# A change to a kernel

A Trainium2 kernel in Tile. Each change is traced through the code before it is run; then its result is given, and at the end why.

## The inputs

From the reference program:

~~~python
D_MODEL = 1024
BATCH = 1
SEQ = 4096
DEPTH = 1
DEC_BATCH = 1
DEC_SEQ = 1024
PAST_LEN = 128
N_MEM = 256
HEAD_DIM = 64
D_HY = 384
N_ATT_HEADS = 6
D_ATT = N_ATT_HEADS * HEAD_DIM
N_MEM_HEADS = 4
D_MEM = N_MEM_HEADS * HEAD_DIM
D_MIX = D_HY + D_ATT + D_MEM
D_IN = 3 * D_HY + 3 * D_ATT + D_MEM + D_MIX
FILTER_BANDS = 16
FILTER_EMB = 1 + 2 * FILTER_BANDS
FILTER_HIDDEN = 64
DECAY_TARGET = 1e-2
FAST_DECAY_PCT = 0.3
SLOW_DECAY_PCT = 1.5
DILATED_CONFIGS = ((128, 1), (512, 4), (2048, 16))
N_BUCKETS = 32
MAX_DISTANCE = 1024
RMS_EPS = 1e-6
NEG_INF = -1e30
kernel_name = 'hymba_hyena_dilated_memxattn_encoder'
_drawn_inputs = setup_inputs
def setup_inputs(seed: int = 0) -> dict:
    key = jax.random.key(seed)
    ks = jax.random.split(key, 24)
    f32 = jnp.float32
    nrm = lambda k, shape, s: jax.random.normal(k, shape, f32) * s
    gain = lambda k, shape: 1.0 + 0.02 * jax.random.normal(k, shape, f32)
    return {
        'x_prompt': jax.random.normal(ks[0], (BATCH, SEQ, D_MODEL), f32),
        'x_sample': jax.random.normal(ks[1], (DEC_BATCH, DEC_SEQ, D_MODEL), f32),
        'mem_prompt': jax.random.normal(ks[2], (BATCH, N_MEM, D_MODEL), f32),
        'mem_sample': jax.random.normal(ks[3], (DEC_BATCH, N_MEM, D_MODEL), f32),
        'norm_in': gain(ks[4], (DEPTH, D_MODEL)),
        'w_in': nrm(ks[5], (DEPTH, D_MODEL, D_IN), D_MODEL ** -0.5),
        'hy_conv_w': nrm(ks[6], (DEPTH, 3, 3 * D_HY), 3 ** -0.5),
        'hy_conv_b': nrm(ks[7], (DEPTH, 3 * D_HY), 0.02),
        'hy_filt_w1': nrm(ks[8], (DEPTH, FILTER_EMB, FILTER_HIDDEN), FILTER_EMB ** -0.5),
        'hy_filt_b1': nrm(ks[9], (DEPTH, FILTER_HIDDEN), 0.02),
        'hy_filt_freq': gain(ks[10], (DEPTH, FILTER_HIDDEN)),
        'hy_filt_w2': nrm(ks[11], (DEPTH, FILTER_HIDDEN, FILTER_HIDDEN), FILTER_HIDDEN ** -0.5),
        'hy_filt_b2': nrm(ks[12], (DEPTH, FILTER_HIDDEN), 0.02),
        'hy_filt_w3': nrm(ks[13], (DEPTH, FILTER_HIDDEN, 2 * D_HY), FILTER_HIDDEN ** -0.5),
        'hy_skip': nrm(ks[14], (DEPTH, D_HY), 1.0),
        'att_q_norm': gain(ks[15], (DEPTH, HEAD_DIM)),
        'att_k_norm': gain(ks[16], (DEPTH, HEAD_DIM)),
        'mem_norm': gain(ks[17], (DEPTH, D_MODEL)),
        'w_mem_kv': nrm(ks[18], (DEPTH, D_MODEL, 2 * D_MEM), D_MODEL ** -0.5),
        'mem_q_norm': gain(ks[19], (DEPTH, HEAD_DIM)),
        'mem_k_norm': gain(ks[20], (DEPTH, HEAD_DIM)),
        'w_out': nrm(ks[21], (DEPTH, D_MIX, D_MODEL), D_MIX ** -0.5),
        'rel_bias': nrm(ks[22], (N_BUCKETS, N_ATT_HEADS), 0.1),
    }
def setup_inputs(seed=0):
    import zlib
    import numpy as np
    out = dict(_drawn_inputs(seed))
    spreads = {}
    factors = {'norm_in': 3.165,
     'hy_conv_b': 3.739,
     'hy_filt_b1': 4.713,
     'hy_filt_freq': 6.913,
     'hy_filt_b2': 4.14,
     'att_q_norm': 49.01,
     'att_k_norm': 38.614,
     'mem_norm': 21.779,
     'mem_q_norm': 22.235,
     'mem_k_norm': 22.53,
     'rel_bias': 64.0}
    for name, (base, spread) in spreads.items():
        noise = np.random.default_rng([zlib.crc32(name.encode()), seed]).standard_normal(out[name].shape)
        drawn = base * np.exp(spread * noise) if base else spread * noise
        out[name] = __import__('jax').numpy.asarray(drawn.astype(out[name].dtype))
    for name, factor in factors.items():
        out[name] = (out[name] * factor).astype(out[name].dtype)
    return out
~~~

## The kernel

This version passes the check below. Parts that the changes do not touch are left out, as marked.

~~~python
import math
from contextlib import ExitStack
import numpy as np
import concourse.bass as bass
import concourse.tile as tile
from concourse import mybir
from concourse._compat import with_exitstack
from concourse.bass_isa import ReduceOp
from concourse.masks import make_identity
F32 = mybir.dt.float32
F32R = mybir.dt.float32r
F16 = mybir.dt.float16
I32 = mybir.dt.int32
AF = mybir.ActivationFunctionType
ALU = mybir.AluOpType
AX = mybir.AxisListType
PSUM = bass.MemoryType.PSUM
DRAM = bass.MemoryType.DRAM
P = 128
DM = 1024
KC = DM // P
DH = 384
H = 6
HM = 4
E = 64
NMEM = 256
EPS = 1e-6
NEG = -1e30
CONFIGS = ((128, 1), (512, 4), (2048, 16))
C_QH, C_QL, C_MQ, C_K = 0, 768, 1152, 1664
ROW = C_K + 768
E1 = E + 1
VH = H * E1
VW = VH + DH
YW = VH + H
N1 = 128
TWO_PI = 2.0 * math.pi
MAGIC = 12582912.0
def _split16(a):
    a = np.asarray(a, np.float64)
    hi = a.astype(np.float16)
    lo = (a - hi.astype(np.float64)).astype(np.float16)
    return hi, lo
def shape_constants(L):
    f32 = np.float32
    N = 2 * L
    NB = N // N1
# ... lines 48 to 59 left out
    def w_of(k1):
        ph = -TWO_PI * ((np.outer(n2, k2) / NB) % 1.0 + ((n2[:, None] * k1) % N) / N)
        return np.cos(ph), np.sin(ph)
    def real_of(k1):
        wr, wi = w_of(k1)
        return np.block([[wr, wi], [-wi, wr]]), np.block([[wr.T, -wi.T], [wi.T, wr.T]]) * 0.5
    q = P // (2 * NB)
    G = -(-K1 // q)
# ... lines 68 to 94 left out
def common_constants():
# ... lines 96 to 108 left out
    c["delta"] = np.ascontiguousarray(np.tile(np.abs(lin)[None, :], (P, 1)))
# ... lines 110 to 120 left out
    c["mask"] = np.tile(np.where(np.abs(rel) <= 64, 0.0, NEG).astype(np.float32)[None], (H, 1))
# ... lines 122 to 124 left out
IDLE_F, K_F, C_FFN = 50000, 2.6, 1800
K_C, IDLE_1, IDLE_2, IDLE_3, IDLE_M = 1.35, (34000, 28000), (9000, 16000), 18000, 60000
K_A, IDLE_A, GATE_IDLE = 0.77, 35000, 15000
LAG_I, WS_BUFS = 7, 6
MIX, K_Q = 0.3, 0.77
AHEAD = 2
GP = 6000000
PREP_AT = 0, 2, 4, 6
def weave(tc, *streams):
    live = [[g, 0.0, p] for g, p in streams]
    while live:
        s = min(live, key=lambda v: v[1])
        tc.cur_priority = s[2]
        try:
            s[1] += next(s[0])
        except StopIteration:
            live.remove(s)
        s[2] = tc.cur_priority
def scaled(gen, k):
    for cost in gen:
        yield cost * (k() if callable(k) else k)
def pipe(n, *stages):
    for t in range(n + max(lag for lag, _ in stages)):
        for lag, stage in stages:
            if 0 <= t - lag < n:
                yield from stage(t - lag)
class Layer:
    def __init__(self, ctx, tc, x, out, seqs):
        self.tc, self.nc = tc, tc.nc
        self.x, self.out, self.seqs = x, out, seqs
        self.const = ctx.enter_context(tc.tile_pool(name="const", bufs=1))
        self.dram = ctx.enter_context(tc.tile_pool(name="dram", bufs=1, space=DRAM))
        self.hts, self.rows, self.vrows = {}, {}, {}
        self.yc, self.ym, self.gt = {}, {}, {}
        self.s_d, self.x0_d, self.as_d, self.bs, self.cv = {}, {}, {}, {}, {}
        self.kmT, self.vm, self.rn = {}, {}, {}
    def ld(self, out, in_):
        self.nc.sync.dma_start(out=out, in_=in_)
    def st(self, out, in_):
        self.nc.sync.dma_start(out=out, in_=in_)
    def rsqrt(self, pool, v, n, tag):
        nc = self.nc
        y = pool.tile([P, n], F32, tag=tag + "y", name="rs_y")
        t = pool.tile([P, n], F32, tag=tag + "t", name="rs_t")
        nc.vector.reciprocal(t, v)
        nc.scalar.activation(out=y, in_=t, func=AF.Sqrt)
        nc.vector.tensor_tensor(out=t, in0=y, in1=y, op=ALU.mult)
        nc.vector.scalar_tensor_tensor(out=t, in0=t, scalar=-0.5, in1=v, op0=ALU.mult, op1=ALU.mult)
        nc.vector.scalar_tensor_tensor(out=y, in0=t, scalar=1.5, in1=y, op0=ALU.add, op1=ALU.mult)
        return y
    def pow2(self, out, m):
        self.nc.vector.tensor_single_scalar(
            out=out.bitcast(I32), in_=m.bitcast(I32), scalar=0x7F800000, op=ALU.bitwise_and
        )
    def wsplit(self, pool, parts, S, gain=None, tag="ws", bufs=3):
        nc = self.nc
        n = len(parts)
        ws = []
        a = pool.tile([P, 4, 4], F32, tag=tag + "a", name="wsa", bufs=2)
        for j, (src, _, _) in enumerate(parts):
            w = pool.tile([P, KC, P], F32, tag=tag, name="ws", bufs=bufs)
            self.ld(w, src)
            if gain is not None:
                nc.gpsimd.tensor_tensor(out=w, in0=w, in1=gain.unsqueeze(2).to_broadcast([P, KC, P]), op=ALU.mult)
            nc.vector.tensor_reduce(
                out=a[:, 0, j:j + 1], in_=w, axis=AX.XY, op=ALU.max, apply_absolute_value=True
            )
            ws.append(w)
        nc.gpsimd.partition_all_reduce(a[:, 1, :n], a[:, 0, :n], P, ReduceOp.max)
        nc.vector.tensor_scalar_max(a[:, 1, :n], a[:, 1, :n], 1e-30)
        self.pow2(a[:, 2, :n], a[:, 1, :n])
        nc.vector.tensor_scalar_mul(S, a[:, 2, :n], 1.0 / 16.0)
        nc.vector.reciprocal(a[:, 3, :n], S)
        for j, (_, dhi, dlo) in enumerate(parts):
            w = ws[j]
            nc.scalar.activation(out=dhi, in_=w, func=AF.Identity, scale=a[:, 3, j:j + 1])
            for k in range(0, KC, 4):
                nc.vector.scalar_tensor_tensor(
                    out=dlo[:, k:k + 4], in0=w[:, k:k + 4], scalar=a[:, 3, j:j + 1], in1=dhi[:, k:k + 4],
                    op0=ALU.mult, op1=ALU.subtract,
                )
    def wparts(self, src, cols, dst):
        return [
            (src[:, c:c + P].rearrange("(k p) n -> p k n", p=P), dst[:, :, 0, d * P:(d + 1) * P],
             dst[:, :, 1, d * P:(d + 1) * P])
            for d, c in cols
        ]
    def mm3(self, out, lh, ll, rh, rl, n, pick_l, pick_r, cols=512):
        nc = self.nc
        for k in range(n):
            nc.tensor.matmul(out, pick_l(lh, k), pick_r(rh, k), start=(k == 0), stop=False)
            nc.tensor.matmul(out, pick_l(lh, k), pick_r(rl, k), start=False, stop=False)
            nc.tensor.matmul(out, pick_l(ll, k), pick_r(rh, k), start=False, stop=(k == n - 1))
            yield 3 * 0.425 * cols
    def setup(self):
        nc, c, x = self.nc, self.const, self.x
        self.ident = c.tile([P, P], F32, name="ident")
        make_identity(nc, self.ident)
        self.ident16 = c.tile([P, P], F16, name="ident16")
        nc.vector.tensor_copy(self.ident16, self.ident)
        self.ones = c.tile([P, P], F32, name="ones")
        nc.vector.memset(self.ones, 1.0)
        self.g_in = c.tile([P, KC], F32, name="g_in")
        self.ld(self.g_in, x["norm_in"][0].rearrange("(k p) -> p k", p=P))
        self.cinv = {}
        for i, (off, L) in enumerate(self.seqs):
            self.kmT[i] = c.tile([P, 2 * HM, NMEM], F16, name=f"kmT{i}")
            self.vm[i] = c.tile([P, 2, HM * E1 + HM * E], F16, name=f"vm{i}")
            self.rows[i] = self.dram.tile([L, ROW], F16, name=f"rows{i}")
            self.vrows[i] = self.dram.tile([L, VW], F16, name=f"vrows{i}")
            self.s_d[i] = self.dram.tile([3, P, L], F32, name=f"s_d{i}")
            self.x0_d[i] = self.dram.tile([3, P, L], F32, name=f"x0_d{i}")
            self.cv[i] = self.dram.tile([3, P, L], F32, name=f"cv{i}")
            NB = 2 * L // N1
            G = -(-65 // (P // (2 * NB)))
            self.as_d[i] = self.dram.tile([P, NB, 768], F16, name=f"as_d{i}")
            self.as_d[i, "k"] = self.dram.tile([P, NB, 768], F16, name=f"as_k{i}")
            self.bs[i] = self.dram.tile([P, G, 768], F16, name=f"bs{i}")
            self.yc[i] = [self.dram.tile([L, YW], F32, name=f"yc{i}_{j}") for j in range(3)]
            self.ym[i] = self.dram.tile([L, 256], F32, name=f"ym{i}")
            self.gt[i] = [self.dram.tile([P, KC, 512], F32, name=f"gt{i}_{b}") for b in range(L // 512)]
            for b in range(L // 512):
                self.hts[i, b] = self.dram.tile([P, 4, 16, P], F16, name=f"hts{i}_{b}")
    def setup_late(self):
        nc, c, x = self.nc, self.const, self.x
        self.g_mem = c.tile([P, KC], F32, name="g_mem")
        self.ld(self.g_mem, x["mem_norm"][0].rearrange("(k p) -> p k", p=P))
        self.S_v = c.tile([P, H], F32, name="S_v")
        self.S_mem = c.tile([P, 4], F32, name="S_mem")
        gains = c.tile([P, 4, E], F32, name="gains")
        for i, nm in enumerate(("att_q_norm", "att_k_norm", "mem_q_norm", "mem_k_norm")):
            self.ld(gains[:, i], x[nm][0].partition_broadcast(P))
        self.gk = c.tile([P, 2, E], F32, name="gk")
        nc.vector.tensor_tensor(out=self.gk, in0=gains[:, 0:4:2], in1=gains[:, 1:4:2], op=ALU.mult)
        a = c.tile([P, 2, 4], F32, name="gsc")
        for i in range(2):
            nc.vector.tensor_reduce(
                out=a[:, i, 0:1], in_=self.gk[:, i], axis=AX.X, op=ALU.max, apply_absolute_value=True
            )
        nc.vector.tensor_scalar_max(a[:, :, 0:1], a[:, :, 0:1], 1e-30)
        self.pow2(a[:, :, 1:2], a[:, :, 0:1])
        nc.vector.reciprocal(a[:, :, 2:3], a[:, :, 1:2])
        for i in range(2):
            nc.vector.tensor_scalar_mul(self.gk[:, i], self.gk[:, i], a[:, i, 2:3])
        self.lsc = c.tile([P, 2, 3], F32, name="lsc")
        nc.vector.tensor_scalar_mul(self.lsc[:, :, 0:1], a[:, :, 1:2], E ** -0.5)
        nc.vector.tensor_scalar_mul(self.lsc[:, :, 1:2], a[:, :, 2:3], E ** 0.5)
        nc.vector.tensor_scalar_mul(self.lsc[:, :, 2:3], a[:, :, 1:2], -(E ** -0.5))
        self.dft = c.tile([P, 4, P], F16, name="dft")
        self.ld(self.dft, x["dft"].rearrange("p (a b) -> p a b", a=4))
        for i in range(len(self.seqs)):
            self.cinv[i] = c.tile([P, 2, 64], F16, name=f"cinv{i}")
            self.ld(self.cinv[i], x[f"cinv{i}"].rearrange("p (a b) -> p a b", a=2))
    def norm_rows(self, pool, srcs, batch):
        nc = self.nc
        xts = []
        for src in srcs:
            xts.append(pool.tile([P, DM], F32, tag="xt", name="xt", bufs=4))
            self.ld(xts[-1], src)
        for t0 in range(0, len(srcs), batch):
            v = pool.tile([P, batch], F32, tag=f"nv{batch}", name="nv", bufs=2)
            xns = []
            for t in range(batch):
                xn = pool.tile([P, DM], F32, tag="xn", name="xn", bufs=4)
                nc.scalar.activation(out=xn, in_=xts[t0 + t], func=AF.Square, accum_out=v[:, t:t + 1])
                xns.append(xn.bitcast(F16))
            nc.vector.tensor_scalar(out=v, in0=v, scalar1=1.0 / DM, scalar2=EPS, op0=ALU.mult, op1=ALU.add)
            r = self.rsqrt(pool, v, batch, f"n{batch}")
            for t, xn in enumerate(xns):
                xt = xts[t0 + t]
                nc.scalar.activation(out=xn[:, :DM], in_=xt, func=AF.Identity, scale=r[:, t:t + 1])
                nc.vector.scalar_tensor_tensor(
                    out=xn[:, DM:], in0=xt, scalar=r[:, t:t + 1], in1=xn[:, :DM], op0=ALU.mult, op1=ALU.subtract
                )
                yield xn
    def prep_block(self, pool, i, b, hT, batch):
        srcs = [self.x[f"x{i}"][t * P:(t + 1) * P, :] for t in range(4 * b, 4 * b + 4)]
        for t, xn in enumerate(self.norm_rows(pool, srcs, batch)):
            self.nc.sync.dma_start_transpose(out=hT[:, t], in_=xn)
            if t == 3:
                self.st(self.hts[i, b], hT)
            yield
    def qkv_weights(self, pool, wpool):
        nc = self.nc
        self.hA = [pool.tile([P, 16, P], F16, tag=f"r{j}", name=f"hA{j}", bufs=1) for j in range(3)]
        self.wA = [
            pool.tile([P, KC, 2, w], F16, tag=f"w{j}", name=f"wA{j}", bufs=1) for j, w in enumerate((512, 512, 384))
        ]
        self.mem23 = pool
        win = self.x["w_in"][0]
        src_cols = (
            [1152 + P * j for j in range(3)] + [2304 + P * j for j in range(2)]
            + [1536 + P * j for j in range(3)] + [1920 + P * j for j in range(3)]
        )
        S = self.const.tile([P, 11], F32, name="S_w")
        self.S2 = self.const.tile([P, 16], F32, name="S2")
        self.Sr = Sr = self.const.tile([P, 16], F32, name="Sr")
        for js, wA in zip(((0, 1, 2, 3), (4, 5, 6, 7), (8, 9, 10)), self.wA):
            parts = self.wparts(win, [(d, src_cols[j]) for d, j in enumerate(js)], wA)
            self.wsplit(wpool, parts, S[:, js[0]:js[-1] + 1], self.g_in, bufs=4)
            for j in js:
                dst = Sr[:, 2 * j:2 * j + 2] if j < 8 else self.S_v[:, 2 * j - 16:2 * j - 14]
                nc.vector.tensor_copy(dst, S[:, j:j + 1].to_broadcast([P, 2]))
        nc.vector.scalar_tensor_tensor(out=self.S2, in0=Sr, scalar=1.0 / E, in1=Sr, op0=ALU.mult, op1=ALU.mult)
    def qkv(self, pool, ps, extra):
        nc = self.nc
        S2, Sr = self.S2, self.Sr
        tiles = [(i, b) for i, (off, L) in enumerate(self.seqs) for b in range(L // P)]
        starts = (0, 512, 1024)
        zss, hs = {}, {}
        def load(n):
            i, b = tiles[n]
            hs[n] = self.hA[n % 3]
            self.ld(hs[n], self.hts[i, b // 4][:, b % 4])
        def products(n, gi):
            c0, wA = starts[gi], self.wA[gi]
            w, h = wA.shape[3], hs[n]
            if gi == 0:
                if n + 1 < len(tiles):
                    load(n + 1)
                zss[n] = pool.tile([P, 1024], F32, tag="zs", name="zs", bufs=2)
            z = ps.tile([P, 512], F32, tag="d", name="z", bufs=2)
            yield from self.mm3(
                z[:, :w], 0, 1, 0, 1, KC, lambda a, k: h[:, KC * a + k, :], lambda a, k: wA[:, k, a, :], w
            )
            if c0 < 1024:
                nc.scalar.activation(out=zss[n][:, c0:c0 + w], in_=z[:, :w], func=AF.Copy)
            else:
                self.v_rows(pool, tiles[n], z)
            if gi == 1:
                self.qk_rows(pool, tiles[n], zss.pop(n))
        load(0)
        end = len(tiles) - 2
        for n in range(end):
            if n >= len(tiles) // 2:
                self.tc.cur_priority += 100000
                next(extra, None)
                self.tc.cur_priority -= 100000
            for gi in range(3):
                yield from products(n, gi)
            self.row_done(tiles[n])
        for gi in range(3):
            for n in range(end, len(tiles)):
                yield from products(n, gi)
            self.gate_fetch(gi)
        for t in tiles[end:]:
            self.row_done(t)
    def row_done(self, t):
        if (t[1] + 1) * P == self.seqs[t[0]][1]:
            self.done.add(t[0])
    def v_rows(self, pool, t, zv):
        nc = self.nc
        i, b = t
        vr = pool.tile([P, VW], F16, tag="vr", name="vr", bufs=2)
        vh = vr[:, :VH].rearrange("p (h e) -> p h e", e=E + 1)
        vz = zv[:, :DH].rearrange("p (h e) -> p h e", e=E)
        nc.gpsimd.memset(vh[:, :, E:E + 1], 1.0)
        nc.scalar.activation(out=vh[:, :, 0:E], in_=vz, func=AF.Copy)
        nc.vector.tensor_tensor(
            out=vr[:, VH:].rearrange("p (h e) -> p h e", e=E), in0=vz, in1=vh[:, :, 0:E], op=ALU.subtract
        )
        self.st(self.vrows[i][b * P:(b + 1) * P, :], vr)
    def qk_rows(self, pool, t, zs):
        nc = self.nc
        i, b = t
        S2, Sr = self.S2, self.Sr
        sq = pool.tile([P, 1024], F32, tag="sq", name="sq", bufs=1)
        nc.gpsimd.tensor_tensor(out=sq, in0=zs, in1=zs, op=ALU.mult)
        v = pool.tile([P, 16], F32, tag="hv", name="hv", bufs=2)
        nc.vector.reduce_sum(out=v, in_=sq.rearrange("p (h e) -> p h e", e=E), axis=AX.X)
        nc.vector.tensor_tensor(out=v, in0=v, in1=S2, op=ALU.mult)
        nc.vector.tensor_scalar_add(v, v, EPS)
        r = self.rsqrt(pool, v, 16, "h")
        nc.vector.tensor_tensor(out=r, in0=r, in1=Sr, op=ALU.mult)
        qn = zs.rearrange("p (h e) -> p h e", e=E)
        nc.vector.tensor_tensor(out=qn, in0=qn, in1=r.unsqueeze(2).to_broadcast([P, 16, E]), op=ALU.mult)
        nc.gpsimd.tensor_tensor(
            out=qn[:, 10:16], in0=qn[:, 10:16],
            in1=self.gk[:, 0].unsqueeze(1).to_broadcast([P, 6, E]), op=ALU.mult,
        )
        rw = pool.tile([P, ROW], F16, tag="rw", name="rw", bufs=2)
        rqh = rw[:, C_QH:C_QL].rearrange("p (h a e) -> p h a e", a=2, e=E)
        rql = rw[:, C_QL:C_MQ].rearrange("p (h e) -> p h e", e=E)
        rm = rw[:, C_MQ:C_K].rearrange("p (h a e) -> p h a e", a=2, e=E)
        rk = rw[:, C_K:ROW].rearrange("p (h b e) -> p h b e", b=4, e=E)
        kn = qn[:, 10:16].rearrange("p (h b) e -> p h b e", b=2)
        for a in range(2):
            nc.scalar.activation(out=rqh[:, :, a, :], in_=qn[:, 0:6], func=AF.Copy)
        nc.vector.tensor_tensor(out=rql, in0=qn[:, 0:6], in1=rqh[:, :, 0, :], op=ALU.subtract)
        nc.scalar.activation(out=rm[:, :, 0, :], in_=qn[:, 6:10], func=AF.Copy)
        nc.vector.tensor_tensor(out=rm[:, :, 1, :], in0=qn[:, 6:10], in1=rm[:, :, 0, :], op=ALU.subtract)
        nc.scalar.activation(out=rk[:, :, 0:4:3, :], in_=kn, func=AF.Copy)
        nc.gpsimd.tensor_tensor(out=rk[:, :, 1:3, :], in0=kn, in1=rk[:, :, 0:4:3, :], op=ALU.subtract)
        self.st(self.rows[i][b * P:(b + 1) * P, :], rw)
    def memory_kv(self, pool, ps):
        nc, x = self.nc, self.x
        wm = pool.tile([P, KC, 2, 512], F16, name="wm", bufs=1)
        S = self.S_mem
        for j in (0, 2):
            self.wsplit(
                pool, self.wparts(x["w_mem_kv"][0], [(j + d, (j + d) * P) for d in range(2)], wm), S[:, j:j + 2],
                self.g_mem,
            )
        Sr = pool.tile([P, 2, 4], F32, name="Srm", bufs=1)
        for j in range(2):
            nc.vector.tensor_copy(Sr[:, 0, 2 * j:2 * j + 2], S[:, j:j + 1].to_broadcast([P, 2]))
        nc.vector.scalar_tensor_tensor(out=Sr[:, 1], in0=Sr[:, 0], scalar=1.0 / E, in1=Sr[:, 0], op0=ALU.mult, op1=ALU.mult)
        self.S_vm = self.const.tile([P, HM], F32, name="S_vm")
        for j in range(2):
            nc.vector.tensor_copy(self.S_vm[:, 2 * j:2 * j + 2], S[:, 2 + j:3 + j].to_broadcast([P, 2]))
        todo = [(i, b) for i in range(len(self.seqs)) for b in range(2)]
        hTs = []
        for xn in self.norm_rows(pool, [x[f"mem{i}"][b * P:(b + 1) * P, :] for i, b in todo], 4):
            hT = pool.tile([P, 16, P], F16, tag="hT", name="hT", bufs=4)
            nc.sync.dma_start_transpose(out=hT, in_=xn)
            hTs.append(hT)
        yield IDLE_M
        for n, (i, b) in enumerate(todo):
            hT = hTs[n]
            z = ps.tile([P, 512], F32, tag="e", name="z", bufs=2)
            yield from self.mm3(z, 0, 1, 0, 1, KC, lambda a, k: hT[:, KC * a + k, :], lambda a, k: wm[:, k, a, :])
            sq = pool.tile([P, 256], F32, tag="sq", name="sq", bufs=1)
            nc.scalar.activation(out=sq[:, 0:256], in_=z[:, :256], func=AF.Square)
            v = pool.tile([P, 4], F32, tag="mv", name="mv", bufs=2)
            nc.vector.reduce_sum(out=v, in_=sq[:, 0:256].rearrange("p (h e) -> p h e", e=E), axis=AX.X)
            nc.vector.tensor_tensor(out=v, in0=v, in1=Sr[:, 1], op=ALU.mult)
            nc.vector.tensor_scalar_add(v, v, EPS)
            r = self.rsqrt(pool, v, 4, "m")
            nc.vector.tensor_tensor(out=r, in0=r, in1=Sr[:, 0], op=ALU.mult)
            kn = pool.tile([P, 4, E], F32, tag="kn", name="kn", bufs=1)
            nc.vector.tensor_tensor(
                out=kn, in0=z[:, :256].rearrange("p (h e) -> p h e", e=E),
                in1=r.unsqueeze(2).to_broadcast([P, 4, E]), op=ALU.mult,
            )
            nc.vector.tensor_tensor(
                out=kn, in0=kn, in1=self.gk[:, 1].unsqueeze(1).to_broadcast([P, 4, E]), op=ALU.mult
            )
            rw = pool.tile([P, 2, HM, 2, E], F16, tag="mrw", name="mrw", bufs=1)
            for a in range(2):
                nc.scalar.activation(out=rw[:, 0, :, a, :], in_=kn, func=AF.Copy)
            for a in range(2):
                nc.vector.tensor_tensor(out=rw[:, 1, :, a, :], in0=kn, in1=rw[:, 0, :, a, :], op=ALU.subtract)
            nc.sync.dma_start_transpose(
                out=self.kmT[i][:, :, b * P:(b + 1) * P], in_=rw.rearrange("p a h b e -> p (a h b e)")
            )
            vh = self.vm[i][:, b, :HM * E1].rearrange("p (h e) -> p h e", e=E1)
            vz = z[:, 256:512].rearrange("p (h e) -> p h e", e=E)
            nc.gpsimd.memset(vh[:, :, E:E1], 1.0)
            nc.scalar.activation(out=vh[:, :, 0:E], in_=vz, func=AF.Copy)
            nc.vector.tensor_tensor(
                out=self.vm[i][:, b, HM * E1:].rearrange("p (h e) -> p h e", e=E), in0=vz, in1=vh[:, :, 0:E],
                op=ALU.subtract,
            )
            yield 0
    def bias_tables(self, pool, ps):
        nc, x, c = self.nc, self.x, self.const
        oh = pool.tile([32, 3, 3 * P], F32, name="oh", bufs=1)
        self.ld(oh, x["onehot"].rearrange("p (a b) -> p a b", a=3))
        rb = pool.tile([32, H], F32, name="rb", bufs=1)
        self.ld(rb, x["rel_bias"])
        mask = pool.tile([H, 3 * P], F32, name="mask", bufs=1)
        self.ld(mask, x["mask"])
        yield 6000
        self.tab_d = self.dram.tile([3, H, P * 384], F32, name="tab_d")
        for cf in range(3):
            e = ps.tile([P, 512], F32, tag="e", name="e", bufs=2)
            nc.tensor.matmul(e[:H, :384], rb, oh[:, cf, :], start=True, stop=True)
            t = pool.tile([H, 384], F32, tag="tb", name="tb", bufs=3)
            nc.vector.scalar_tensor_tensor(
                out=t, in0=e[:H, :384], scalar=self.lsc[:H, 0, 1:2], in1=mask, op0=ALU.mult, op1=ALU.add
            )
            self.st(self.tab_d[cf].rearrange("h (p x) -> h p x", x=384), t.unsqueeze(1).to_broadcast([H, P, 384]))
            yield 700
    def hyena_filter(self, pool, psf):
        nc, x = self.nc, self.x
        small = pool.tile([P, 5], F32, name="fsm", bufs=1)
        for j, nm in enumerate(("hy_filt_b1", "hy_filt_freq", "hy_filt_b2")):
            for a in range(2):
                self.ld(small[64 * a:64 * a + 64, j:j + 1], x[nm][0].unsqueeze(1))
        nc.vector.tensor_tensor(out=small[:, 3:4], in0=small[:, 0:1], in1=small[:, 1:2], op=ALU.mult)
        nc.vector.tensor_tensor(out=small[:, 4:5], in0=small[:, 2:3], in1=small[:, 1:2], op=ALU.mult)
        w1 = pool.tile([66, P], F32, name="fw1", bufs=1)
        w2 = pool.tile([P, P], F32, name="fw2", bufs=1)
        nc.vector.memset(w1, 0.0)
        nc.vector.memset(w2, 0.0)
        for a in range(2):
            self.ld(w1[33 * a:33 * a + 33, 64 * a:64 * a + 64], x["hy_filt_w1"][0])
            self.ld(w2[64 * a:64 * a + 64, 64 * a:64 * a + 64], x["hy_filt_w2"][0])
        w3 = pool.tile([P, DH], F32, tag="kt", name="fw3", bufs=2)
        for a in range(2):
            self.ld(w3[64 * a:64 * a + 64, :], x["hy_filt_w3"][0][:, a * DH:(a + 1) * DH])
        m = pool.tile([P, 6], F32, name="fm", bufs=1)
        nc.vector.tensor_reduce(out=m[:, 0:1], in_=w3, axis=AX.X, op=ALU.max, apply_absolute_value=True)
        nc.gpsimd.partition_all_reduce(m[:, 1:2], m[:, 0:1], P, ReduceOp.max)
        nc.vector.tensor_scalar_max(m[:, 1:2], m[:, 1:2], 1e-18)
        self.pow2(m[:, 2:3], m[:, 1:2])
        nc.vector.tensor_scalar_mul(m[:, 2:3], m[:, 2:3], 1.0 / 16.0)
        nc.vector.reciprocal(m[:, 3:4], m[:, 2:3])
        w3s = pool.tile([P, 2, DH], F16, name="fw3s", bufs=1)
# ... lines 524 to 529 left out
        delta = pool.tile([P, DH], F32, tag="kt", name="delta", bufs=2)
        self.ld(delta, x["delta"])
        yield from self.filter_time(pool, psf, small, w1, w2, w3s, delta, m)
    def filter_time(self, pool, psf, small, w1, w2, w3s, delta, m):
        nc, x = self.nc, self.x
        hid, dec, step, ksum = {}, {}, {}, {}
        for i, (off, L) in enumerate(self.seqs):
            hid[i] = pool.tile([P, L], F32, name=f"hid{i}", bufs=1)
            tneg = pool.tile([P, 2], F32, name=f"tneg{i}", bufs=1)
            self.ld(tneg, x[f"tneg{i}"])
            dec[i] = pool.tile([P, DH], F32, name=f"dec{i}", bufs=1)
            nc.scalar.activation(out=dec[i], in_=delta, func=AF.Exp, scale=tneg[:, 0:1])
            step[i] = pool.tile([P, DH], F32, name=f"step{i}", bufs=1)
            nc.scalar.activation(out=step[i], in_=delta, func=AF.Exp, scale=tneg[:, 1:2])
            ksum[i] = pool.tile([P, DH], F32, name=f"ksum{i}", bufs=1)
        bd = [pool.tile([P, 2, 8, P], F16, name=f"bd{j}", bufs=1) for j in range(2)]
        for j in range(2):
            nc.gpsimd.memset(bd[j], 0.0)
        def sin_layer(dst, src_ps, frb):
            a = pool.tile([P, 512], F32, tag="fa", name="fa", bufs=2)
            r = pool.tile([P, 512], F32, tag="fr", name="fr", bufs=2)
# ... lines 551 to 563 left out
        def first(n):
            i, b = blocks[n]
            ft = pool.tile([66, 512], F32, tag="ft", name="ft", bufs=2)
            self.ld(ft, x[f"feats{i}"][:, b * 512:(b + 1) * 512])
            p1 = psf.tile([P, 512], F32, tag="e", name="p1", bufs=2)
            nc.tensor.matmul(p1, w1, ft, start=True, stop=True)
            yield C_FFN
            h1s[n] = pool.tile([P, 512], F32, tag="h1", name="h1", bufs=3)
            sin_layer(h1s[n], p1, small[:, 3:4])
        def second(n):
            i, b = blocks[n]
            p2 = psf.tile([P, 512], F32, tag="f", name="p2", bufs=3)
            nc.tensor.matmul(p2, w2, h1s.pop(n), start=True, stop=True)
            yield C_FFN
            sin_layer(hid[i][:, b * 512:(b + 1) * 512], p2, small[:, 4:5])
# ... lines 579 to 600 left out
        def taps(n):
# ... lines 602 to 605 left out
            f = psf.tile([P, 512], F32, tag="e", name="f", bufs=2)
# ... lines 607 to 610 left out
            kt = pool.tile([P, DH], F32, tag="kt", name="kt", bufs=2)
            nc.vector.tensor_tensor(out=kt, in0=f[:, :DH], in1=dec[i], op=ALU.mult)
            nc.gpsimd.tensor_tensor(out=dec[i], in0=dec[i], in1=step[i], op=ALU.mult)
            ks = kss[n] = pool.tile([P, 2, DH], F16, tag="ks", name="ks", bufs=3)
# ... lines 615 to 621 left out
        def stage1(n):
            i, n2 = cols[n]
            if n2 % 4 == 0:
                avs[0] = pool.tile([P, 4, 2, DH], F16, tag="fav", name="fav", bufs=1)
            av, ks = avs[0], kss.pop(n)
            a1 = psf.tile([P, 512], F32, tag="f", name="a1", bufs=3)
# ... lines 628 to 637 left out
        for i in range(len(self.seqs)):
            kn = psf.tile([P, 512], F32, tag="e", name="kn", bufs=2)
            nc.tensor.matmul(kn[:, :DH], self.ones, ksum[i], start=True, stop=True)
            yield 650
            v = pool.tile([P, DH], F32, tag="kt", name="kv", bufs=2)
            nc.vector.tensor_scalar(out=v, in0=kn[:, :DH], scalar1=m[:, 4:5], scalar2=None, op0=ALU.add)
            self.rn[i] = self.const.tile([P, DH], F32, name=f"rn{i}")
            nc.vector.tensor_scalar_mul(self.rn[i], self.rsqrt(pool, v, DH, "kr"), 128.0 / 16.0)
    def groups_of(self, i):
        NB = 2 * self.seqs[i][1] // N1
        return NB, P // (2 * NB)
    def load_stage(self, pool, i, src, g0, n, tag, nb, bufs=2):
        nc = self.nc
        NB, q = self.groups_of(i)
        if q == 1:
            t = pool.tile([P, nb, 768], F16, tag=tag, name=tag, bufs=bufs)
# ... lines 654 to 657 left out
        t = pool.tile([P, nb, 768], F16, tag=tag, name=tag, bufs=bufs)
# ... lines 659 to 676 left out
    def batches(self, i, nb):
        NB, q = self.groups_of(i)
        if q > 1:
            return [(g, min(nb, 17 - g)) for g in range(0, 17, nb)]
        return [(0, 1)] + [(g, min(nb, 64 - g)) for g in range(1, 64, nb)] + [(64, 1)]
    def hyena_weights(self, pool, wpool):
        nc, x = self.nc, self.x
        wh = pool.tile([P, KC, 2, 1152], F16, name="wh", bufs=1)
        cw = pool.tile([P, 9, 3], F32, name="cw", bufs=1)
        cb = pool.tile([P, 9], F32, name="cb", bufs=1)
        self.hy = wh, cw, cb
        for js in ((0,), (3, 6), (1, 4, 7), (2, 5, 8)):
            sh = pool.tile([P, len(js)], F32, name=f"Sh{js[0]}", bufs=1)
            self.wsplit(wpool, self.wparts(x["w_in"][0], [(j, j * P) for j in js], wh), sh, self.g_in, bufs=WS_BUFS)
            if js[0] == 0:
                for j in range(3):
                    self.ld(cw[:, :, j], x["hy_conv_w"][0][j].rearrange("(c p) -> p c", p=P))
                self.ld(cb, x["hy_conv_b"][0].rearrange("(c p) -> p c", p=P))
            for n, j in enumerate(js):
                nc.vector.tensor_scalar_mul(cw[:, j], cw[:, j], sh[:, n:n + 1])
            yield
    def hyena_proj(self, pool, ps):
        nc = self.nc
        tail = pool.tile([P, 9, 2], F32, name="tail", bufs=1)
        self.smax = {}
        blocks = [(i, b) for i, (off, L) in enumerate(self.seqs) for b in range(L // 512)]
        def load(n, batch=1):
            hT = pool.tile([P, 4, 16, P], F16, tag="hB", name="hB", bufs=2)
            return hT, self.prep_block(pool, *blocks[n], hT, batch)
        self.tc.cur_priority -= 1500000
        with self.pool("p1w", side="right") as wpool:
            ws = self.hyena_weights(pool, wpool)
            nxt, prep = load(0, 4)
            for _ in prep:
# ... lines 711 to 716 left out
        for n, (i, b) in enumerate(blocks):
            L = self.seqs[i][1]
            nb = L // 512
            if b == 0:
                self.smax[i] = self.const.tile([P, 3, nb], F32, name=f"smax{i}")
# ... lines 722 to 728 left out
            for c in range(3):
                us = []
                for g in range(3):
# ... lines 732 to 734 left out
                    z = ps.tile([P, 512], F32, tag="d", name="zh", bufs=2)
# ... lines 736 to 740 left out
                    zb = pool.tile([P, 516], F32, tag="zb", name="zb", bufs=2)
# ... lines 742 to 750 left out
                    u = pool.tile([P, 514], F32, tag=f"u{g}", name="u", bufs=1)
# ... lines 752 to 768 left out
    def att_tiles(self):
        out = []
        for i, (off, L) in enumerate(self.seqs):
            for cf, (win, dil) in enumerate(CONFIGS):
                n = L // dil
                if n == 64:
# ... lines 775 to 786 left out
    def load_group(self, pool, g):
# ... lines 788 to 791 left out
        qT = g["qT"] = pool.tile([P, 9, 256], F16, tag="qT", name="qT", bufs=AHEAD + 1)
# ... lines 793 to 795 left out
        kT = pool.tile([P, 6, 384], F16, tag="kT", name="kT", bufs=AHEAD + 1)
        nk = g["k1"] - g["k0"]
        v = pool.tile([P, 3, VW], F16, tag="v", name="v", bufs=2)
# ... lines 799 to 804 left out
        else:
# ... lines 806 to 811 left out
            g["chunks"] = {s: j for j, s in enumerate(cuts)}
            full = [j for j, (s, e) in enumerate(zip(cuts, ends)) if e - s == 128]
            part = [j for j, (s, e) in enumerate(zip(cuts, ends)) if e - s != 128]
            if full:
                f0, nf = full[0], len(full)
# ... lines 817 to 824 left out
    def work_list(self):
        def spread(a, b, start=0.0):
            keyed = [(n / len(a), 0, n, g) for n, g in enumerate(a)]
            keyed += [(start + (1.0 - start) * (n + 0.5) / len(b), 1, n, g) for n, g in enumerate(b)]
            return [v[3] for v in sorted(keyed, key=lambda v: v[:3])]
        groups = self.att_tiles()
        out = []
        for i, (off, L) in enumerate(self.seqs):
            mine = [g for g in groups if g["seq"] == i]
            mine = spread(mine, [dict(seq=i, mem=True, q0=256 * b, nq=256) for b in range(L // 256)])
            out = spread(out, mine, MIX) if out else mine
        return out
    def attention(self, pool, ps):
        nc = self.nc
        zero = pool.tile([P, 256], F32, name="zero", bufs=1)
# ... lines 840 to 848 left out
        tiles = [(gi, t) for gi, g in enumerate(groups) for t in range(g["nq"] // P)]
        state = {}
        def scores(n):
# ... lines 852 to 880 left out
            pt = st["pt"] = pool.tile([P, H, 256], F32, tag="pt", name="pt", bufs=4)
            st["y"] = pool.tile([P, YW], F32, tag="y", name="y", bufs=4)
            mx = st["mx"] = pool.tile([P, H], F32, tag="mx", name="mx", bufs=4)
            qs = slice(t * P, (t + 1) * P)
            for heads in units:
                s = ps.tile([P, 2, 256], F32, tag="e", name="s", bufs=2)
# ... lines 887 to 907 left out
        def exps(n):
            st = state[n]
            nh, y, pt, W = st["H"], st["y"], st["pt"], st["W"]
            nc.vector.tensor_scalar_mul(y[:, VH:VH + nh], st["mx"][:, :nh], -1.0)
            for h in range(nh):
                nc.scalar.activation(out=pt[:, h, :W], in_=pt[:, h, :W], func=AF.Exp, bias=y[:, VH + h:VH + h + 1])
                yield 0
        def turns(n):
# ... lines 916 to 918 left out
            for pr in range(st["H"] // 2):
                tt = ps.tile([P, 2, 2, P], F32, tag="f", name="tt", bufs=3)
# ... lines 921 to 923 left out
                th = pool.tile([P, 2, 2, P], F16, tag="th", name="th", bufs=4)
                tl = pool.tile([P, 2, 2, P], F16, tag="tl", name="tl", bufs=4)
# ... lines 926 to 937 left out
        def values(n):
# ... lines 939 to 941 left out
            yp = ps.tile([P, 512], F32, tag="g", name="yp", bufs=1)
# ... lines 943 to 967 left out
    def attended(self, pool, st, yp):
        nc = self.nc
        g, q0, y = st["g"], st["q0"], st["y"]
        if st["mem"]:
            sm = pool.tile([P, HM], F32, tag="sm", name="sm", bufs=3)
# ... lines 973 to 988 left out
    def gate_prep(self, pool):
        self.wgd = self.dram.tile([P, 8, KC * 2 * P], F16, name="wgd")
        self.Sg = self.const.tile([P, 8], F32, name="Sg")
        for j in range(8):
            w = pool.tile([P, KC, 2, P], F16, tag="wgp", name="wgp", bufs=1)
            self.wsplit(pool, self.wparts(self.x["w_in"][0], [(0, 2560 + j * P)], w), self.Sg[:, j:j + 1], self.g_in, tag="gws", bufs=1)
            self.st(self.wgd[:, j, :], w.rearrange("p k a n -> p (k a n)"))
            yield
    def gate_fetch(self, step):
# ... lines 998 to 1000 left out
        def chunks(*where):
            for j, tag in where:
                w = self.wg[j] = pool.tile([P, KC, 2, P], F16, tag=tag, name="wg", bufs=1)
                self.ld(w, self.wgd[:, j, :].rearrange("p (k a n) -> p k a n", k=KC, a=2))
# ... lines 1005 to 1007 left out
        if step < 2:
            self.hG.append(pool.tile([P, 4, 16, P], F16, tag=f"w{step}", name="hG", bufs=1))
            self.gate_block(step)
        else:
            chunks((2, "r0"), (3, "r1"), (4, "r2"))
            w = pool.tile([P, 3, KC, 2, P], F16, tag="w2", name="wg", bufs=1)
# ... lines 1014 to 1017 left out
    def gate_block(self, n):
        i, b = [(i, b) for i, (off, L) in enumerate(self.seqs) for b in range(L // 512)][n]
        self.ld(self.hG[n % 2], self.hts[i, b])
        return self.hG[n % 2]
    def gates(self, pool, ps):
# ... lines 1023 to 1026 left out
        for n, (i, b) in enumerate(blocks):
# ... lines 1028 to 1030 left out
            for j in range(8):
                z = ps.tile([P, 512], F32, tag="d", name="zg", bufs=2)
# ... lines 1033 to 1037 left out
                o = pool.tile([P, 512], F32, tag="go", name="go", bufs=3)
                nc.scalar.activation(out=o, in_=z, func=AF.Identity, scale=Sg[:, j:j + 1])
                self.st(self.gt[i][b][:, j, :], o)
    def long_conv(self, ps, i):
        nc, x = self.nc, self.x
        L = self.seqs[i][1]
        NB, q = self.groups_of(i)
        nb = L // 512
        m = self.const.tile([P, 3, 4], F32, name=f"lm{i}")
# ... lines 1047 to 1052 left out
        with self.pool("pc1") as sub:
            s16 = sub.tile([P, 3, 2 * L], F16, name="s16", bufs=1)
            for t0 in range(0, L, 1024):
                for c in range(3):
                    sv = s16[:, c].rearrange("p (a l) -> p a l", a=2)
                    t = sub.tile([P, 1024], F32, tag="sl", name="sl", bufs=2)
# ... lines 1059 to 1071 left out
        with self.pool("pc3") as sub:
            big = sub.tile([P, 3, L], F32, name="big", bufs=1)
            yield from self.conv_stage3(sub, ps, i, big, m)
    def conv_stage1(self, pool, ps, i, s16):
        nc = self.nc
        L = self.seqs[i][1]
# ... lines 1078 to 1080 left out
        def turn(n2):
            tp = ps.tile([P, 1024], F16, tag="f", name="tp", bufs=3)
            for c in range(3):
                nc.tensor.transpose(tp[:, c * P:(c + 1) * P], views[c][:, n2, :], self.ident16)
            yield 180
            tss[n2] = pool.tile([P, DH], F16, tag="ts", name="ts", bufs=3)
            nc.scalar.activation(out=tss[n2], in_=tp[:, :DH], func=AF.Copy)
        def stage1(n2):
            if n2 % 4 == 0:
                avs[0] = pool.tile([P, 4, 2, DH], F16, tag="av", name="av", bufs=2)
            av, ts = avs[0], tss.pop(n2)
            a1 = ps.tile([P, 512], F32, tag="e", name="a1", bufs=2)
            nc.tensor.matmul(a1[:, :DH], self.dft[:, 2, :], ts, start=True, stop=False)
            nc.tensor.matmul(a1[:, :DH], self.dft[:, 3, :], ts, start=False, stop=True)
            yield 330
            nc.scalar.activation(out=av[:, n2 % 4, 0], in_=a1[:, :DH], func=AF.Copy)
            nc.vector.tensor_tensor(out=av[:, n2 % 4, 1], in0=a1[:, :DH], in1=av[:, n2 % 4, 0], op=ALU.subtract)
            if n2 % 4 == 3:
                self.st(self.as_d[i][:, n2 - 3:n2 + 1, :], av.rearrange("p n a c -> p n (a c)"))
        yield from pipe(NB, (2, stage1), (0, turn))
    def conv_stage2(self, pool, ps, i):
        nc, x = self.nc, self.x
        NB, q = self.groups_of(i)
        PASSES = ((0, 0), (0, 1), (1, 0))
# ... lines 1105 to 1109 left out
        def load(nb):
            g0, n = batches[nb]
            w = loaded[nb] = {}
            w["k"] = self.load_stage(pool, i, self.as_d[i, "k"], g0, n, "fk2", 4)
            w["x"] = self.load_stage(pool, i, self.as_d[i], g0, n, "fa2", 4)
            w["m"] = pool.tile([P, 4, 2, 2, P], F16, tag="mt", name="mt", bufs=3)
            self.ld(w["m"][:, :n], x[f"mats{i}"][g0:g0 + n].rearrange("g p (m a b) -> p g m a b", m=2, a=2))
        load(0)
        def spectrum(g):
# ... lines 1119 to 1123 left out
            kt = kts[g] = pool.tile([P, 2, DH], F32, tag="kt", name="kt", bufs=3)
            kp = ps.tile([P, 512], F32, tag="e", name="kp", bufs=2)
# ... lines 1126 to 1137 left out
        def product(g):
# ... lines 1139 to 1141 left out
            xp = ps.tile([P, 512], F32, tag="f", name="xp", bufs=3)
# ... lines 1143 to 1148 left out
            t = [pool.tile([P, DH], F32, tag=f"p{v}", name="p", bufs=2) for v in range(2)]
# ... lines 1150 to 1157 left out
            yy = yys[g] = pool.tile([P, 2, DH], F16, tag="yy", name="yy", bufs=LAG_I)
            nc.scalar.activation(out=yy[:, 0], in_=t[0], func=AF.Copy)
            nc.gpsimd.tensor_tensor(out=yy[:, 1], in0=t[0], in1=yy[:, 0], op=ALU.subtract)
        def inverse(g):
# ... lines 1162 to 1164 left out
            if j == 0:
                w["o"] = pool.tile([P, 4, 2, DH], F16, tag="bo", name="bo", bufs=2)
            bo = w["o"]
            bp = ps.tile([P, 512], F32, tag="e", name="bp", bufs=2)
# ... lines 1169 to 1176 left out
    def conv_stage3(self, pool, ps, i, out, m):
        nc = self.nc
        L = self.seqs[i][1]
# ... lines 1180 to 1182 left out
        def load(n0):
            bt = pool.tile([P, nbat, 768], F16, tag="bt", name="bt", bufs=2)
# ... lines 1185 to 1198 left out
        for n0 in range(0, NB, nbat):
# ... lines 1200 to 1202 left out
            for c in range(3):
                o = ps.tile([P, nbat, 64], F32, tag="f", name="o", bufs=3)
# ... lines 1205 to 1216 left out
    def out_weights(self, pool, wpool):
        nc, x = self.nc, self.x
        self.wo = wo = pool.tile([P, KC, 2, DM], F32R, name="wo", bufs=1)
        for k in range(KC):
            w = wpool.tile([P, DM], F32, tag="wos", name="wos", bufs=2)
            self.ld(w, x["w_out"][0][k * P:(k + 1) * P, :])
            nc.scalar.activation(out=wo[:, k, 0], in_=w, func=AF.Copy)
            nc.vector.tensor_tensor(out=wo[:, k, 1], in0=w, in1=wo[:, k, 0].bitcast(F32), op=ALU.subtract)
    def output(self, lpool, rpool, ps):
        nc, x, wo = self.nc, self.x, self.wo
        skip = lpool.tile([P, 3], F32, name="skip", bufs=1)
        self.ld(skip, x["hy_skip"][0].rearrange("(c p) -> p c", p=P))
        B = 256
        blocks = [(i, b) for i, (off, L) in enumerate(self.seqs) for b in range(L // B)]
        def hy(n):
# ... lines 1232 to 1235 left out
            for nm, d in (("hc", self.cv[i]), ("hs", self.s_d[i]), ("hx", self.x0_d[i])):
                t = pool.tile([P, 3, B], F32, tag=nm, name=nm, bufs=1)
                self.ld(t, d[:, :, sl].rearrange("c p l -> p c l"))
                ld3.append(t)
            g = pool.tile([P, KC, B], F32, tag="gg", name="gg", bufs=1)
# ... lines 1241 to 1249 left out
            mx = pool.tile([P, 3, B], F32, tag="mxh", name="mxh", bufs=1)
            nc.gpsimd.tensor_tensor(out=mx, in0=cvt, in1=g[:, 0:3], op=ALU.mult)
            return g, mx
        def merge(n, t):
# ... lines 1254 to 1256 left out
            y3 = pool.tile([P, 3, YW], F32, tag="y3", name="y3", bufs=2)
            for j in range(3):
                self.ld(y3[:, j], self.yc[i][j][t0:t0 + P])
            ya = pool.tile([P, 640], F32, tag="ya", name="ya", bufs=2)
            self.ld(ya[:, DH:640], self.ym[i][t0:t0 + P])
            xr = pool.tile([P, DM], F32, tag="xr", name="xr", bufs=2)
            self.ld(xr, x[f"x{i}"][t0:t0 + P, :])
            w = pool.tile([P, 3, H], F32, tag="mw", name="mw", bufs=2)
            d = pool.tile([P, 3, H], F32, tag="md", name="md", bufs=2)
# ... lines 1266 to 1297 left out
        def mixed(k):
# ... lines 1299 to 1302 left out
            hi = rpool.tile([P, KC, P], F32R, tag="mhi", name="mhi", bufs=2)
            lo = rpool.tile([P, KC, P], F32R, tag="mlo", name="mlo", bufs=2)
            mm = rpool.tile([P, 5, P], F32, tag="mm", name="mm", bufs=2)
            for c0, nchunk in ((0, 4), (4, 1)):
                tp = ps.tile([P, 4, P], F32, tag="f", name="ot", bufs=3)
# ... lines 1308 to 1318 left out
        for k, (n, t) in enumerate(todo):
# ... lines 1320 to 1325 left out
            for hf in range(2):
# ... lines 1327 to 1330 left out
                o = ps.tile([P, 512], F32, tag="d", name="oo", bufs=2)
# ... lines 1332 to 1340 left out
    def load_tables(self, pool):
        nc = self.nc
        self.tab = []
        for cf in range(3):
            t = pool.tile([P, H, 256], F32, name=f"tab{cf}", bufs=1)
# ... lines 1346 to 1351 left out
        bm = pool.tile([P, P], F32, name="bm", bufs=1)
        self.ld(bm, self.x["bmask"])
        self.tabp = pool.tile([P, H, P], F32, name="tabp", bufs=1)
# ... lines 1355 to 1357 left out
    def pool(self, name, space=None, side=None):
        kw = {"space": space} if space is not None else {}
        return self.tc.tile_pool(name=name, bufs=1, side=side, reuse_waits="tile", **kw)
    def run(self):
        with self.tc.manual_schedule(engines={mybir.EngineType.PE}):
            self.phases()
    def phases(self):
# ... lines 1365 to 1368 left out
        def sub(gen, side=None):
            with self.pool("sub", side=side) as pool:
                yield from gen(pool)
        with self.pool("ps", PSUM) as ps:
            with self.pool("p1") as pool:
                def filters():
                    yield IDLE_F
                    self.setup_late()
                    yield from scaled(sub(lambda p: self.hyena_filter(p, ps), "right"), K_F)
                    yield from scaled(sub(lambda p: self.bias_tables(p, ps), "right"), K_F)
# ... lines 1379 to 1381 left out
            def dense():
                with self.pool("p2a", side="right") as wpool:
                    with self.pool("p2w", side="right") as tpool:
                        self.qkv_weights(wpool, tpool)
                    tc.cur_priority = 5 * step
                    with self.pool("p2", side="right") as pool:
                        yield from self.qkv(pool, ps, self.gate_prep(wpool))
                    tc.cur_priority = 8 * step
                    self.gating = True
                    with self.pool("p3g", side="right") as pool:
                        yield from self.gates(pool, ps)
            def side():
                for i in range(last + 1):
                    yield from scaled(self.long_conv(ps, i), K_C)
                yield from sub(lambda p: self.memory_kv(p, ps))
                tc.cur_priority = 6 * step
                with self.pool("p3") as pool:
                    yield from scaled(self.attention(pool, ps), lambda: K_A if self.gating else K_Q)
            weave(tc, (dense(), 3 * step), (side(), 4 * step))
            tc.cur_priority = 9 * step
            with self.pool("p4w") as wpool:
                with self.pool("p4s") as tpool:
                    self.out_weights(wpool, tpool)
                with self.pool("p4l") as lpool, self.pool("p4r", side="right") as rpool:
                    for _ in self.output(lpool, rpool, ps):
                        pass
@with_exitstack
def tile_layer(ctx: ExitStack, tc: tile.TileContext, x, out, seqs):
    Layer(ctx, tc, x, out, seqs).run()
_SEQS = ((0, 4096), (4096, 1024))
_PARAMS = [
# ... lines 1413 to 1416 left out
def device_inputs(inputs, seqs, xs, mems):
    arrays = {n: np.ascontiguousarray(inputs[n]) for n in _PARAMS}
    arrays.update(common_constants())
    for i, (off, L) in enumerate(seqs):
        arrays[f"x{i}"] = np.ascontiguousarray(np.asarray(inputs[xs[i]]).reshape(L, DM))
        arrays[f"mem{i}"] = np.ascontiguousarray(np.asarray(inputs[mems[i]]).reshape(NMEM, DM))
        for k, v in shape_constants(L).items():
            arrays[f"{k}{i}"] = v
    return {k: np.ascontiguousarray(v) for k, v in arrays.items()}
def kernel(**inputs):
# ... lines 1427 to 1432 left out
    for name, a in arrays.items():
        feed[f"in_{name}"] = a
        aps[name] = nc.dram_tensor(f"in_{name}", a.shape, mybir.dt.from_np(a.dtype), kind="ExternalInput").ap()
    outs = [nc.dram_tensor(f"out_{i}", (L, DM), F32, kind="ExternalOutput").ap() for i, (_, L) in enumerate(seqs)]
# ... lines 1437 to 1443 left out
~~~

## The check

Each version is built for the chip and then run in the instruction-level simulator with its race detector on. The run must end, and the outputs must be finite and agree with the reference within bounds. A version can fail by a data race, a semaphore race, a deadlock, NaN or inf, wrong values, a read of memory that it has not written, or a refusal by the build. The simulator fills memory that was never written with NaN and refuses most reads of bytes that still belong to an earlier tile. Tile gives a tile its slot at its first write; tiles of one tag take their slots in the order in which the code first writes them, while other ready work may be reordered; a deadlock over slots is found when the kernel is built.

## Change 1, to the kernel above

~~~diff
--- before.py
+++ after.py
@@ -321,7 +321,7 @@
         self.Sr = Sr = self.const.tile([P, 16], F32, name="Sr")
         for js, wA in zip(((0, 1, 2, 3), (4, 5, 6, 7), (8, 9, 10)), self.wA):
             parts = self.wparts(win, [(d, src_cols[j]) for d, j in enumerate(js)], wA)
-            self.wsplit(wpool, parts, S[:, js[0]:js[-1] + 1], self.g_in, bufs=4)
+            self.wsplit(wpool, parts, S[:, js[0]:js[-1] + 1], self.g_in, bufs=3)
             for j in js:
                 dst = Sr[:, 2 * j:2 * j + 2] if j < 8 else self.S_v[:, 2 * j - 16:2 * j - 14]
                 nc.vector.tensor_copy(dst, S[:, j:j + 1].to_broadcast([P, 2]))
~~~

### Trace

1. The diff has one hunk, in `qkv_weights`. The call `self.wsplit(wpool, parts, S[:, js[0]:js[-1] + 1], self.g_in, bufs=4)` becomes `bufs=3`. It touches the tag "ws" in `wpool`, which is the pool "p2w" opened on the right side in `dense()`. Each slot is `[P, KC, P]` F32, that is 8*128*4 = 4096 bytes per partition. No PSUM bank, shape or index changes. The tag "wsa" keeps its `bufs=2`.

2. Tiles per call. The loop runs over `js` of `(0, 1, 2, 3)`, `(4, 5, 6, 7)` and `(8, 9, 10)`. `parts` therefore has 4, 4 and 3 entries.

3. Lifetimes inside `wsplit`. The first loop does `w = pool.tile(..., tag=tag, name="ws", bufs=bufs)`, then `self.ld(w, src)`, the gpsimd multiply by `gain` and the `tensor_reduce` into `a[:, 0, j:j + 1]`, then `ws.append(w)`. The second loop reads every `ws[j]` again: `nc.scalar.activation(out=dhi, in_=w, ..., scale=a[:, 3, j:j + 1])` and `scalar_tensor_tensor(... in0=w[:, k:k + 4], scalar=a[:, 3, j:j + 1] ...)`. So each of the n tiles stays live from its load until the second loop.

4. First trip by hand, n = 4 with 3 slots. Tile w0 takes slot 0 at its DMA write, w1 slot 1, w2 slot 2. Tile w3 is first written by `self.ld(w, src)` at j = 3 and needs a slot that one of w0, w1, w2 has released. A release depends on all accessors of a tile. For w0 the last accessors are the activation into `dhi` and the two `scalar_tensor_tensor` operations into `dlo`, for j = 0 in the second loop.

5. Can w0's second-loop readers run before w3 is loaded? They take `a[:, 3, 0:1]` as their scale. That comes from `nc.vector.reciprocal(a[:, 3, :n], S)`, where S comes from `a[:, 2, :n]`, which comes from `a[:, 1, :n]`, written by `nc.gpsimd.partition_all_reduce(a[:, 1, :n], a[:, 0, :n], P, ReduceOp.max)` with n = 4. That instruction reads columns 0 to 3 of row 0. Column 3 is written by the `tensor_reduce` of w3, which reads w3 after its load.

6. The chain closes: load of w3 waits for the release of w0, w1 or w2; each release waits for second-loop readers; those wait for the all-reduce; the all-reduce waits for the `tensor_reduce` of w3; that waits for the load of w3. All three held tiles have the same dependence, so no choice of slot escapes it, and reordering of ready work does not help because none of these instructions becomes ready.

7. Is the slot count perhaps larger because another caller uses the tag "ws" with a bigger `bufs` in the same pool? `wpool` here is `tpool` from `self.pool("p2w", side="right")`, opened just for `self.qkv_weights(wpool, tpool)`. `hyena_weights` passes its own "p1w" pool with `WS_BUFS` = 6; `memory_kv` passes its own sub pool; `gate_prep` uses the tag "gws". Nothing else sizes "ws" in "p2w", and the pool default is `bufs=1`. Three slots it is.

8. Does a count in the passing code disagree? `hyena_weights` has at most 3 parts per call against 6 slots. `memory_kv` has 2 parts with the default 3. `gate_prep` has 1 part with `bufs=1`. The earlier value here was 4 for 4 parts. Each of these calls has at least as many slots as parts, which fits the reading that all parts of one call must be held together.

9. Could the builder take the late tile's load as an overwrite instead of a wait? The second-loop reads of w0 come after w3's first write in code order, and w0 is released only after all its accessors. The allocation therefore waits instead of handing out live bytes, so neither stale data nor a race precedes the stall. Space is smaller by 4096 bytes, so a refusal for room is not in question.

10. The omitted parts of `phases` do not alter this, since the call and its pool are printed in `dense()`. The third group, with 3 parts, would fit in 3 slots, but the first group is met earlier.

11. Forecast: the first `wsplit` call in `qkv_weights` needs four "ws" tiles live at once and has three slots. The cycle of step 6 exists on every schedule, and slot deadlock is found when the kernel is built. The result is a deadlock.

Verdict before the run: it deadlocks (chance of passing: 2 in 100).

### Result

The version deadlocked.

~~~text
DeadlockException: Deadlock detected!
Tile ws_5910 (needed by I-5911, InstDMACopy from kernel.py::162) is waiting for a slot of tag 'ws' (without tag= or offset=, a tile's tag is its name) of pool 'p2w' (bufs=3); all of that tag's slots are held by ws_5898, ws_5902, ws_5906.
Tile wg_16214 (needed by I-16215, InstDMACopy from kernel.py::162) is waiting for a slot of tag 'r0' of pool 'p2a' (bufs=1); all of that tag's slots are held by hA0_5888.
Tile wg_16216 (needed by I-16217, InstDMACopy from kernel.py::162) is waiting for a slot of tag 'r1' of pool 'p2a' (bufs=1); all of that tag's slots are held by hA1_5889.
Tile wg_16218 (needed by I-16219, InstDMACopy from kernel.py::162) is waiting for a slot of tag 'r2' of pool 'p2a' (bufs=1); all of that tag's slots are held by hA2_5890.
If the tiles on a line above must be live at the same time, raise bufs= for their tag or give some of them another tag.
  line 1437, in kernel: with tile.TileContext(nc, schedule_with_timeline_sim=True) as tc:
~~~

## Trying a fix

Steps 4 to 6 found this: ws_5910 is the fourth "ws" tile of one `wsplit` call in "p2w", and ws_5898, ws_5902 and ws_5906 hold its three slots. A repair must cap the parts per call at three while `bufs=3` stays.

~~~diff
--- before.py
+++ after.py
@@ -322,5 +322,6 @@
         for js, wA in zip(((0, 1, 2, 3), (4, 5, 6, 7), (8, 9, 10)), self.wA):
             parts = self.wparts(win, [(d, src_cols[j]) for d, j in enumerate(js)], wA)
-            self.wsplit(wpool, parts, S[:, js[0]:js[-1] + 1], self.g_in, bufs=3)
+            for k in range(0, len(js), 2):
+                self.wsplit(wpool, parts[k:k + 2], S[:, js[k]:js[k:k + 2][-1] + 1], self.g_in, bufs=3)
             for j in js:
                 dst = Sr[:, 2 * j:2 * j + 2] if j < 8 else self.S_v[:, 2 * j - 16:2 * j - 14]
~~~

The calls now take 2, 2, 2, 2, 2 and 1 parts, so none holds more than three tiles before its all-reduce. Each scale belongs to one part's own maximum, so the values stay. The waits on hA0, hA1 and hA2 should clear once the weights are made. The "wsa" tag now turns over six times in two slots, each freed by its own call. The left-out scheduling code is a small remaining risk. Chance of passing: 94 in 100.

The patched version passed the check.

The run confirms that calls of at most two parts build with `bufs=3` and still pass; on a chip the patched version was not run. The patch cures the fault and keeps the smaller slot count. It gives up one shared all-reduce per group: the eleven parts now take six `wsplit` calls instead of three. The printed callers of `wsplit` show no other place to mend. A call of three parts would also fit three slots, which this run did not test. Capping the parts is not the only repair that leaves `bufs=3`, as the text before the patch has it: the message also offers another tag for some of the tiles, though such a tag takes room of its own.

## Why change 1 failed

The rule comes from the two loops of `wsplit` and from the deadlock message: a tag's slots must be at least the parts of one call, because `partition_all_reduce` reads all n columns before any tile can be released. In the original kernel `bufs=4` met the largest group, `(0, 1, 2, 3)`, exactly. The lines on `r0`, `r1` and `r2` only follow, since `gate_fetch` comes after products that need the `wA` weights; they were gone once the first wait was mended.

On a chip. The build stops while the instructions are being ordered, so no program exists and nothing reaches a chip.

The trace in hindsight. The forecast was right, and steps 4 to 6 decided it. The message bears out step 7, since it prints `bufs=3` for pool 'p2w', and step 9, since the fourth tile waits instead of overwriting. Step 10 rested in part on left-out lines of `phases`, but the printed call and pool suffice. The trace did not name the stalls on `r0`, `r1` and `r2`; they do not change the cause.

To carry over. When a change lowers `bufs` for a tag, count the tiles that one call first writes before the earliest read that can release any of them. Where a reduction over all of them stands before those reads, the slots must cover the largest group.
